# A change to a kernel

A Trainium2 kernel in raw Bass. Each change is traced through the code before it is run; then its result is given, and at the end why.

## The inputs

From the reference program:

~~~python
D_MODEL = 1024
BATCH = 1
SEQ = 512
DEPTH = 2
N_MIXERS = 2
N_A_LAYERS = (DEPTH + 1) // 2
N_B_LAYERS = DEPTH // 2
DA_HEADS = 8
DA_HEAD_DIM = 64
DA_V_DIM = 2 * DA_HEAD_DIM
Q_BLOCK = 128
REL_BUCKETS = 32
REL_MAX_EXACT = REL_BUCKETS // 2
REL_MAX_DIST = 128
SGU_CHUNK = 128
SGU_WIDTH = D_MODEL
SGU_GROUPS = 8
SGU_GROUP_DIM = SGU_WIDTH // SGU_GROUPS
D_FF = 2816
N_MOD = 9
EPS = 1e-6
NEG_INF = -1e30
DEPTH_2 = 1
N_HGRN_LAYERS = (DEPTH_2 + N_MIXERS - 1) // N_MIXERS
N_ATTN_LAYERS = (DEPTH_2 - 1 + N_MIXERS - 1) // N_MIXERS
HGRN_HEAD_DIM = 128
HGRN_HEADS = D_MODEL // HGRN_HEAD_DIM
HGRN_CHUNK = 64
ATTN_HEADS = 16
ATTN_HEAD_DIM = D_MODEL // ATTN_HEADS
DILATED_GROUPS = ((128, 1), (512, 4), (2048, 16))
N_GROUPS = len(DILATED_GROUPS)
ATTN_BLOCK = 128
MLP_HIDDEN = 4 * D_MODEL
NORM_EPS = 1e-6
_drawn_inputs = setup_inputs
def setup_inputs(seed=0):
    out = dict(first_inputs(seed))
    for name, value in second_inputs(seed + 1).items():
        if name != "x":
            out[name + "_2"] = value
    return out
def setup_inputs(seed=0):
    import zlib
    import numpy as np
    out = dict(_drawn_inputs(seed))
    spreads = {}
    factors = {'attn_q_norm': 3.355,
     'attn_k_norm': 4.014,
     'attn_lq2': 7.506,
     'attn_lk2': 5.257,
     'sgu_ln_g': 2.996,
     'sgu_ln_b': 8.0,
     'norm_mix_2': 3.493,
     'norm_mlp_2': 11.484,
     'norm_final_2': 8.091,
     'hgrn_out_norm_2': 14.789}
    for name, (base, spread) in spreads.items():
        noise = np.random.default_rng([zlib.crc32(name.encode()), seed]).standard_normal(out[name].shape)
        drawn = base * np.exp(spread * noise) if base else spread * noise
        out[name] = __import__('jax').numpy.asarray(drawn.astype(out[name].dtype))
    for name, factor in factors.items():
        out[name] = (out[name] * factor).astype(out[name].dtype)
    return out
~~~

## The kernel

This version passes the check below. Parts that the changes do not touch are left out, as marked.

~~~python
import math
from contextlib import ExitStack
import numpy as np
import concourse.bass as bass
from concourse import mybir
F32 = mybir.dt.float32
F32R = mybir.dt.float32r
I32 = mybir.dt.int32
ACT = mybir.ActivationFunctionType
ALU = mybir.AluOpType
P = 128
D = 1024
S = 512
DB = D // P
# ... lines 15 to 18 left out
MODB = N_MOD * DB
TW = 256
KB = 8
# ... lines 22 to 58 left out
class Op:
    def __init__(self, kind, wg=None, wu=None, w=None, layer=0, col=0, row=0, nb=0, kb=KB, ada=0, gate=None,
                 gain=None, shift=None, last=False, pre=None, early=0):
        self.kind, self.wg, self.wu, self.w, self.layer = kind, wg, wu, w, layer
        self.col, self.row, self.nb, self.kb, self.ada = col, row, nb, kb, ada
        self.gate, self.gain, self.shift, self.last, self.pre = gate, gain, shift, last, pre
        self.early, self.then, self.groups = early, None, None
# ... lines 66 to 70 left out
def make_plan():
# ... lines 72 to 84 left out
    for layer in range(2):
# ... lines 86 to 88 left out
        if layer == 0:
            ops.append(Op("attn"))
            ops.append(Op("down", w="attn_w_o", layer=0, row=0, kb=8, gate=(layer, 1), last=True, early=7))
# ... lines 92 to 98 left out
    ops.append(Op("down", w="hgrn_w_out_2", layer=0, row=0, kb=8, gate=None, last=True, early=6))
    ops.append(Op("norm", gain=("vec", V_NORM2 + 8), shift=None))
    for g in range(4):
        ops.append(Op("upsq", w="mlp_w1_2", layer=0, col=g * D))
        ops.append(Op("down", w="mlp_w2_2", layer=0, row=g * D, kb=8, gate=None, last=g == 3))
# ... lines 104 to 109 left out
    for op in ops:
# ... lines 111 to 117 left out
        elif op.kind == "adafin":
# ... lines 119 to 122 left out
            ups[-1].fin, ups[-1].sums, ups[-1].m0 = op.fin, done, DB * ada_block(done[0])[1]
            ms = [ada_block(g)[1] for g in done]
            op.m0, op.m1 = DB * ms[0], DB * (ms[-1] + 1)
# ... lines 126 to 133 left out
        elif op.kind in ("norm", "final"):
# ... lines 135 to 155 left out
def attn_sequence():
# ... lines 157 to 162 left out
    def unit_done(u):
# ... lines 164 to 166 left out
        if u % 2:
            convs.append(("conv", u // 2))
# ... lines 169 to 220 left out
HG_COL = {"g": 3 * D, "v": 2 * D, "f": D, "q": 0}
# ... lines 222 to 228 left out
def hgrn_sequence():
# ... lines 230 to 239 left out
    def unit_done(u):
# ... lines 241 to 243 left out
        if u % 2:
            convs.append(("conv", u // 2))
# ... lines 246 to 294 left out
def build_program(nc, ins, out):
    ops, T = make_plan()
    with ExitStack() as ctx:
# ... lines 298 to 301 left out
        x = sb("x", [P, DB * S])
        h_hi = sb("h_hi", [P, DB * S], F32R)
        h_lo = sb("h_lo", [P, DB * S], F32R)
        a_hi_t = sb("act_hi", [P, DB * S], F32R)
        a_lo_t = sb("act_lo", [P, DB * S], F32R)
        w_raw = sb("w_raw", [P, 2, KB, TW])
        w_hi_t = sb("w_hi_t", [P, 2, KB, TW], F32R)
        w_lo_t = sb("w_lo_t", [P, 2, KB, TW], F32R)
        scr = sb("scr", [P, 12288])
        hidden = sb("hidden", [P, 8 * S])
        sq = sb("sq", [P, 2, S])
        ssq = sb("ssq", [P, S])
        rstd = sb("rstd", [P, S])
        ident = sb("ident", [P, P])
        blk64 = sb("blk64", [P, P])
        ones = sb("ones", [P, P])
        vec = sb("vec", [P, V_COLS])
        mod = sb("mod", [P, 2, MODB])
        gain = sb("gain", [P, 2, 3, DB])
        half_gate = sb("half", [P, 2, 2, DB])
        cact = sb("cact", [P, DB])
        small = sb("small", [P, 64])
        eps_ones = sb("eps_ones", [P, P])
        eps_sq = sb("eps_sq", [P, 1])
        fold = sb("fold", [P, 32])
        ada_r = sb("ada_r", [P, 3 * 32])
        eps = small[:, 0:1]
        qk_gain = small[:, 1:3]
        sub_gain = small[:, 3:4]
        neg_lam = small[:, 4:5]
        one_lb = small[:, 8:16]
        lb = small[:, 16:24]
        stat = small[:, 24:64]
        def at_stat(n):
            return stat[:, 8 * (n % 3):8 * (n % 3) + 8]
        ps = [ctx.enter_context(nc.psum_tensor(f"bank{i}", [P, S], F32)) for i in range(8)]
        bias_rows = nc.dram_tensor("bias_rows", (HEADS, STRIP), F32).ap()
        bias_rep = nc.dram_tensor("bias_rep", (HEADS, P, STRIP), F32).ap()
# ... lines 340 to 349 stand in the diff
        root = [ps[6][:, 0:HS], ps[7][:, 0:HS]]
        H_BANK = (ps[4], ps[5], ps[2])
        pre_sq = scr[:, 0:2 * S].rearrange("p (b n) -> p b n", b=2)
        pre_ssq = scr[:, 2 * S:3 * S]
        pre_rstd = scr[:, 11648:11648 + S]
        vrow = hidden[:, 0:384].rearrange("p (g n) -> p g n", g=3)
        c_row = hidden[0:DB, 384:512]
        lam_in = hidden[:, 512:768]
        lam_mul = hidden[:, 1664:1792]
        b_table = hidden[0:BUCKETS + 1, 768:776]
        b_onehot = hidden[0:BUCKETS + 1, 1024:1024 + STRIP]
        b_strip = hidden[0:HEADS, 0:STRIP]
        X_BANK = (6, 7, 0, 1, 2, 3, 4, 0)
        fin_g = scr[:, 4096:8192].rearrange("p (k t) -> p k t", k=DB)
        FIN_BANK = (0, 1, 6, 4, 5, 0, 1, 6)
        fin_nat = scr[:, 0:4096].rearrange("p (t d) -> p t d", t=TB)
        at_v = scr[:, 0:2048].rearrange("p (b t n) -> p b t n", b=2, t=TB)
        at_qr = scr[:, 3072:3584]
        at_hn = scr[:, 3584:4096]
        at_bias = scr[:, 4096:8192].rearrange("p (h u) -> p h u", h=HEADS)
        at_qk = scr[:, 8192:12288].rearrange("p (b c h t) -> p b c h t", b=2, c=2, h=2)
        at_tr = hidden[:, 0:2048].rearrange("p (k t) -> p k t", k=TB)
        at_s = [hidden[:, 2048:3072].rearrange("p (c t) -> p c t", c=2),
                hidden[:, 3072:4096].rearrange("p (c t) -> p c t", c=2),
                scr[:, 2048:3072].rearrange("p (c t) -> p c t", c=2)]
        sg_v = scr[:, 0:4096].rearrange("p (t d) -> p t d", t=TB)
        sg_u = scr[:, 4096:8192]
        sg_ws = scr[:, 8192:9216].rearrange("p (g t) -> p g t", g=8)
        sg_bs = scr[:, 9216:10240]
        sg_g = vec[:, V_SG:V_SG + 8]
# ... lines 380 to 382 left out
        hg_v = scr[:, 0:1024].rearrange("p (t n) -> p t n", t=TB)
        hg_g = scr[:, 1024:2048].rearrange("p (h t) -> p h t", h=2)
        hg_f = scr[:, 2048:4096].rearrange("p (b t) -> p b t", b=2)
        hg_k = scr[:, 4096:6144].rearrange("p (b t) -> p b t", b=2)
        hg_q = scr[:, 6144:8192].rearrange("p (b t) -> p b t", b=2)
        hg_mask = scr[:, 8192:8192 + LEVELS * 64].rearrange("p (l t) -> p l t", l=LEVELS)
# ... lines 389 to 397 left out
        x_init = sem("x_init")
        ada_sh_in = [sem(f"ada_sh_in{i}") for i in range(2)]
        ada_sc_in = [sem(f"ada_sc_in{i}") for i in range(4)]
        ada_b_in = [sem(f"ada_b_in{i}") for i in range(4)]
# ... lines 402 to 411 left out
        xin = sem("xin")
# ... lines 413 to 415 left out
        init_p = sem("init_p")
# ... lines 417 to 479 left out
        def shift_col(op, kb):
            layer, i = op.shift
            m = 3 * i * DB + kb
            return mod[:, layer, m:m + 1]
        def gate_col(op, nb):
            layer, i = op.gate
            if i == 1:
                m = 5 * DB + nb
                return mod[:, layer, m:m + 1]
            return half_gate[:, layer, i // 2, nb:nb + 1]
        def blk(t, n):
            return t[:, bass.ds(n * S, S)] if not isinstance(n, int) else t[:, n * S:(n + 1) * S]
        def bcast(ap, dims):
            return bass.AP(tensor=ap.tensor, offset=ap.offset, ap=[list(ap.ap[0])] + dims)
        def tile_src(name, layer, row, kb):
            w = ins[name][layer]
            return w[row:row + kb * P, :].rearrange("(k p) n -> p k n", p=P)
        def last_square(n, kb, half):
            if n and half == 0:
                return ps[kb - 6][:, 0:HS]
            return sq[:, kb % 2, half * HS:half * HS + HS]
        n_tiles = T
        tile_kb = [KB] * T
        for op in ops:
            if op.kind == "down":
                tile_kb[op.t0:op.t0 + 4] = [op.kb] * 4
        rest0 = next(op.t0 for op in ops if op.kind == "hgrn") + 2
        def on_dve(t):
            return rest0 <= t < rest0 + HG_RESTS
        def pool_tiles(t):
            return t if t < rest0 else max(rest0, t - HG_RESTS)
# ... lines 511 to 516 stand in the diff
                if not skip_wait:
                    if on_dve(t - 2):
                        sp.wait_ge(w_rest, 4 * (t - 1 - rest0))
                    else:
                        sp.wait_ge(w_lo, 2 * pool_tiles(t - 1))
                sp.dma_start(w_raw[:, slot, 0:kb, :], src).then_inc(raw_in[slot], 16)
            def ada_step(s):
                layer, m = ada_block(s // 8)
                kb = s % 8
                sp.wait_ge(mod_ok, 1)
                if s >= 4:
                    sp.wait_ge(ada_ch, s - 3)
                sp.dma_start(ada_raw[:, s % 4, :], ins["ada_w"][layer][kb * P:(kb + 1) * P, m * D:(m + 1) * D])\
                  .then_inc(ada_in[s % 4], 16)
            rows = [("ada_b", 0, 0, 0, 72), ("ada_b", 1, 1, 0, 72)]
            r = 0
            for name in ("ln_ffn1", "ln_mix", "ln_ffn2", "ln_out"):
                for layer in range(2):
                    rows.append((name, layer, 2, r, 8))
                    r += 8
            for name in ("norm_mix_2", "norm_mlp_2", "norm_final_2", "hgrn_lower_bound_2", "hgrn_out_norm_2"):
                rows.append((name, None if name == "norm_final_2" else 0, 2, r, 8))
                r += 8
            rows.append(("attn_subln", 0, 2, r, 1))
            r += 1
            for name in ("sgu_ln_g", "sgu_ln_b"):
                rows.append((name, 0, 2, r, 8))
                r += 8
            def small_rows(k0, k1):
# ... lines 546 to 577 stand in the diff
            sp.dma_start(fold[:], ins["consts"][:, C_FOLD:C_FOLD + 32]).then_inc(pat_in, 16)
            for op in ops:
                if op.kind == "up":
                    wg = tile_src(op.wg, op.layer, 0, KB)
                    wu = tile_src(op.wu, op.layer, 0, KB)
                    first = op.t0 == 0
                    def pair(i):
                        weight(0, op.t0 + 2 * i, wg[:, :, bass.ds(i * TW + op.col, TW)])
                        weight(1, op.t0 + 2 * i + 1, wu[:, :, bass.ds(i * TW + op.col, TW)])
                    if not first:
                        pair(0)
                    for i in range(op.nb // 2):
                        steps = ada_steps(op, i) if op.ada else ()
                        if op.ada and op.wg == "ffn2_wg" and op.col == i == 0:
                            sp.wait_ge(x_upd, op.x0)
                        for s in steps[:RING - 1]:
                            ada_step(s)
                        if i + 1 < op.nb // 2:
                            pair(i + 1)
                        for s in steps[RING - 1:]:
                            ada_step(s)
                    if first:
                        sp.wait_ge(bias_sb, 2)
                        sp.dma_start(bias_rows, b_strip).then_inc(bias_d, 16)
                elif op.kind in ("down", "upsq"):
                    kb = op.kb if op.kind == "down" else KB
                    row = op.row if op.kind == "down" else 0
                    col = op.col if op.kind == "upsq" else 0
                    w = tile_src(op.w, op.layer, row, kb)
                    for i in range(0, 2):
                        for s in range(2):
                            weight(s, op.t0 + 2 * i + s, w[:, :, bass.ds(i * 2 * TW + (col + s * TW), TW)], kb)
                            if op.t0 == 8:
                                sp.wait_ge(bias_d, 16)
                                for hd in range(4 * i + 2 * s, 4 * i + 2 * s + 2):
                                    src = bass.AP(tensor=bias_rows.tensor, offset=hd * STRIP, ap=[[0, P], [1, STRIP]])
                                    sp.dma_start(bias_rep[hd], src).then_inc(bias_d, 16)
                elif op.kind == "attn":
                    w = tile_src("attn_w_qkv", 0, 0, KB)
                    for i in range(12):
                        if i == 2:
                            sp.wait_ge(x_upd, op.x0)
                            sp.wait_ge(bias_d, 16 * (1 + HEADS))
                            for hd in range(HEADS):
                                src = bass.AP(tensor=bias_rep.tensor, offset=hd * P * STRIP + P - 1,
                                              ap=[[STRIP - 1, P], [1, S]])
                                sp.dma_start(at_bias[:, hd, :], src).then_inc(bias_d, 16)
                        col = (i % 3) * D + (i // 3) * TW
                        weight(i % 2, op.t0 + i, w[:, :, bass.ds(col, TW)])
                elif op.kind == "sgu":
                    w = tile_src("sgu_w_in", 0, 0, KB)
                    for base, col in ((0, D), (4, 0)):
                        for i in range(0, 2):
                            for s in range(2):
                                weight(s, op.t0 + base + 2 * i + s,
                                       w[:, :, bass.ds(i * 2 * TW + (col + s * TW), TW)])
                elif op.kind == "hgrn":
                    w = tile_src("hgrn_w_in_2", 0, 0, KB)
                    for i, (kind, j) in enumerate(HG_TILES):
                        weight(i % 2, op.t0 + i, w[:, :, bass.ds(HG_COL[kind] + j * TW, TW)])
                elif op.kind == "final":
                    for tb in range(TB):
                        sp.wait_ge(fin_a, tb + 1)
                        sp.wait_ge(fin_c, tb + 1)
                        sp.dma_start(out[0, tb * P:(tb + 1) * P, :], fin_nat[:, tb, :]).then_inc(out_d, 16)
                    sp.wait_ge(out_d, 16 * TB)
        @block.gpsimd
        def _(pool):
            for t in range(n_tiles):
                for hf in range(0 if on_dve(t) else 2):
                    k = half_rows(t, hf)
                    pool.wait_ge(w_hi, 2 * t + hf + 1)
                    nc.gpsimd.tensor_tensor(w_lo_t[:, t % 2, k], w_raw[:, t % 2, k], w_hi_t[:, t % 2, k].bitcast(F32),
                                            ALU.subtract).then_inc(w_lo, 1)
        def natural_out(act, op, dst, func, conv):
            for t in range(4):
                for tb in range(TB):
                    act.wait_ge(blk_mm, 2 * (op.t0 + t) + tb // 2 + 1)
                    act.activation(dst[:, tb, t * TW:(t + 1) * TW], ps[NAT_BANKS[t % 2][tb]][:, 0:TW], func)\
                       .then_inc(nat_ev, 1)
                conv(t % 2, op.t0 + 2 + t)
        def attn_act(act, op, conv, inverse_root):
# ... lines 660 to 673 left out
            for step in attn_sequence():
# ... lines 675 to 679 left out
                elif step[0] == "conv":
                    t = op.t0 + step[1] + 2
                    conv(t % 2, t)
# ... lines 683 to 721 left out
        def hgrn_act(act, op, conv, inverse_root):
            act.dma_start(hg_mask, ins["consts"][:, C_MASK:C_MASK + LEVELS * 64]
# ... lines 724 to 745 left out
            for step in hgrn_sequence():
# ... lines 747 to 751 left out
                elif step[0] == "conv":
                    t = op.t0 + step[1] + 2
                    conv(t % 2, t)
# ... lines 755 to 785 left out
        def _(act):
            def conv_half(slot, t, hf):
# ... lines 788 to 792 left out
                act.copy(w_hi_t[:, slot, k], w_raw[:, slot, k]).then_inc(w_hi, 1)
            def conv(slot, t):
                if t < n_tiles:
                    for hf in range(2):
                        conv_half(slot, t, hf)
            def conv_at(slot, t0, i, step):
                conv(slot, t0 + step * i)
# ... lines 800 to 806 left out
                        act.wait_ge(pre_ssq_done, 5 * npre + max(1, kb - 2))
                    act.activation(pre_sq[:, kb % 2, :], blk(x, kb), ACT.Square, scale=vec[:, pre + kb:pre + kb + 1])\
                       .then_inc(pre_sq_done, 1)
            def square_half(n, kb, half, x_count, pre=None, npre=0):
                cols = slice(half * HS, half * HS + HS)
                act.wait_ge(x_upd, x_count)
                act.wait_ge(ssq_done, 9 * n + kb - 2)
                act.activation(last_square(n, kb, half), blk(x, kb)[:, cols], ACT.Square).then_inc(sq_done, 1)
                if pre is not None:
                    act.wait_ge(pre_ssq_done, 5 * npre + kb - 2)
                    act.activation(pre_sq[:, kb % 2, cols], blk(x, kb)[:, cols], ACT.Square,
                                   scale=vec[:, pre + kb:pre + kb + 1]).then_inc(pre_sq_done, 1)
            lns = [0]
            def inverse_root(dst, src, bias, scale, done):
                act.activation(dst, src, ACT.Ln, bias=bias, scale=scale).then_inc(ln_ok, 1)
                lns[0] += 1
                act.wait_ge(ln_ok, lns[0])
                act.activation(dst, dst, ACT.Exp, scale=-0.5).then_inc(done, 1)
            def gained(op, kb, cols):
                act.activation(fin_g[:, kb, cols], blk(x, kb)[:, cols], ACT.Copy, scale=gain_col(op, kb))\
                   .then_inc(fin_x, 1)
            def root_half(n, half, pre):
                act.wait_ge(ssum_mm, 2 * n + half + 1)
                inverse_root(root[half], root[half], eps if pre is None else eps_sq[:], 1.0 / D, root_ok)
            def h_high(op, half, kb):
                k = 8 * half + kb
                act.wait_ge(h_t, op.h0 + k + 1)
                src = h_tmp[k % 3]
                dst = blk(h_hi, kb)[:, half * HS:half * HS + HS]
                if op.shift:
# ... lines 837 to 842 stand in the diff
            act.preload_act_table_set("natural_log_exp_and_others")
            for i, name in enumerate(("attn_lq1", "attn_lk1", "attn_lq2", "attn_lk2")):
                src = bass.AP(tensor=ins[name].tensor, offset=0, ap=[[0, P], [1, 64]])
                act.dma_start(lam_in[:, 64 * i:64 * i + 64], src).then_inc(small_in, 16)
            for i, name in enumerate(("attn_q_norm", "attn_k_norm")):
                for comp in range(2):
                    act.dma_start(qk_gain[64 * comp:64 * comp + 64, i:i + 1],
                                  ins[name][0].rearrange("(p n) -> p n", n=1)).then_inc(small_in, 16)
            act.dma_start(b_onehot, ins["onehot"]).then_inc(small_in, 16)
            act.dma_start(b_table[0:BUCKETS, :], ins["rel_bias"]).then_inc(small_in, 16)
            def x_block(kb):
                act.wait_ge(init_p, 2 + kb)
                act.copy(blk(x, kb), ps[X_BANK[kb]][:]).then_inc(x_init, 1)
            act.wait_ge(xin, 16)
            for tb in range(TB):
                act.activation(x[:, tb * D:(tb + 1) * D], x_nat[:, tb, :], ACT.Square,
                               accum_out=stat[:, 8 + tb:9 + tb]).then_inc(sq_done, 1 if tb < TB - 1 else 7)
            act.wait_ge(sq_done, 10)
            for kb in range(DB):
                x_block(kb)
            pres = 0
            for op in ops:
                nxt = op.t0 + 2
                if op.kind in ("norm", "final"):
                    late = op.down
                    if late is None:
                        act.wait_ge(ssum_mm, 2)
                        act.activation(ps[6][:], ps[6][:], ACT.Ln, bias=eps, scale=1.0 / D).then_inc(ln_ok, 1)
                        lns[0] += 1
                        act.wait_ge(ln_ok, lns[0])
                        act.activation(ps[6][:], ps[6][:], ACT.Exp, scale=-0.5).then_inc(root_ok, 2)
                        conv(0, 0)
                        for kb in range(DB):
# ... lines 876 to 878 left out
                            if kb == 3:
                                conv(1, 1)
# ... lines 881 to 884 left out
                    if op.kind == "final":
                        for half in range(2):
# ... lines 887 to 890 left out
                            inverse_root(stat[:, 2 * half:2 * half + 2], ps[7][:, 2 * half:2 * half + 2], eps, 1.0 / D,
# ... lines 892 to 916 left out
                        if kb == 1:
                            conv_half(t % 2, t, 0)
                        elif kb == 4:
                            conv_half(t % 2, t, 1)
                    if op.pre:
                        act.wait_ge(pre_mm, pres + 1)
                        inverse_root(pre_rstd, ps[3][:], eps, 1.0 / D, pre_root)
                        pres += 1
                    if op.then != "attn":
                        act.preload_act_table(ACT.Sigmoid if op.then == "hgrn" else ACT.Silu)
                elif op.kind == "up":
                    for i in range(0, op.nb // 2):
                        conv_at(0, nxt, i, 2)
                        for b in range(2):
                            act.wait_ge(blk_mm, 4 * i + (2 * (op.t0 + 1) + b + 1))
                            act.activation(blk(hidden, 4 + (2 * i + b) % 4), ps[b][:], ACT.Silu).then_inc(act1, 1)
                        for b in range(2):
                            act.wait_ge(v_done, 2 * i + (op.v0 + b + 3))
                            act.activation(blk(a_hi_t, 2 * i + b), ps[2 + b][:], ACT.Copy).then_inc(a_hi_s, 1)
                        conv_at(1, nxt + 1, i, 2)
                elif op.kind == "upsq":
                    for i in range(0, 2):
                        for s in range(2):
                            for m in (2 * s, 2 * s + 1):
                                act.wait_ge(blk_mm, 4 * i + (2 * op.t0 + m + 1))
                                act.activation(blk(hidden, 4 * i + m), ps[m][:], ACT.Relu).then_inc(act1, 1)
                                act.wait_ge(v_done, 4 * i + (op.v0 + m + 3))
                                act.activation(blk(a_hi_t, 4 * i + m), ps[m][:], ACT.Copy).then_inc(a_hi_s, 1)
                            conv_at(s, nxt + s, i, 2)
                elif op.kind == "down":
# ... lines 947 to 960 stand in the diff
                            square_half(op.n0, kb, 0, op.x0 + kb + 1, op.pre, pres)
                            if op.then == "final":
                                gained(ops[-1], kb, slice(0, HS))
                elif op.kind == "attn":
                    attn_act(act, op, conv, inverse_root)
                elif op.kind == "sgu":
                    act.wait_ge(h_lo_s, op.h0)
                    act.dma_start(sg_wn, ins["sgu_w_s"][0].rearrange("g t s -> t g s")).then_inc(mix_d, 16)
                    act.dma_start(sg_mask, ins["consts"][:, C_CAUSAL:C_CAUSAL + P]).then_inc(mix_d, 16)
                    act.dma_start(sg_bs, bass.AP(tensor=ins["sgu_b_s"].tensor, offset=0, ap=[[0, P], [1, D]]))\
                       .then_inc(mix_d, 16)
                    natural_out(act, op, sg_v, ACT.Gelu, conv)
                    for n in range(8):
                        t = 4 + n // 2
                        act.wait_ge(blk_mm, 2 * (op.t0 + t) + n % 2 + 1)
                        act.activation(blk(sg_u, n), ps[n % 4][:], ACT.Gelu).then_inc(sg_ge, 1)
                        if n % 2:
                            conv(t % 2, nxt + t)
                        if n == 1:
                            act.wait_ge(sg_st, TB)
                            var = stat[:, 0:2 * TB].rearrange("p (t c) -> p t c", c=2)[:, :, 1]
                            act.activation(stat[:, 8:12], var, ACT.Sqrt, bias=eps).then_inc(sg_rt, 1)
                        for g in SG_MIX.get(n, ()):
                            act.wait_ge(sg_go, g + 1)
                            act.copy(blk(a_hi_t, g), sq[:, g % 2, :]).then_inc(a_hi_s, 1)
                elif op.kind == "hgrn":
                    hgrn_act(act, op, conv, inverse_root)
        def v_scratch(small_t):
            return small_t[:, 5:6]
        def attn_dve(dve, op, link):
# ... lines 991 to 1032 left out
        def hgrn_dve(dve, op, link):
# ... lines 1034 to 1076 left out
            for step in hgrn_sequence():
                if step[0] == "rest":
# ... lines 1079 to 1081 left out
                    dve.tensor_tensor(w_lo_t[:, t % 2, rows], w_raw[:, t % 2, rows],
# ... lines 1083 to 1113 left out
        def _(dve):
# ... lines 1115 to 1194 left out
            def derive_gain(layer, i, ln):
                m = (3 * i + 1) * DB
                dve.scalar_tensor_tensor(gain[:, layer, i, :], mod[:, layer, m:m + DB], 1.0,
                                         vec[:, V_LN + 16 * i + 8 * layer:V_LN + 16 * i + 8 * layer + DB],
                                         ALU.add, ALU.mult)
            def derive_half(layer, i):
                m = (3 * i + 2) * DB
                dve.tensor_scalar(half_gate[:, layer, i // 2, :], mod[:, layer, m:m + DB], 0.5, None, ALU.mult)
# ... lines 1203 to 1225 left out
            def row_a(kb):
                dve.wait_ge(ada_sh_in[kb // 4], 16)
                dve.wait_ge(ada_sc_in[kb // 2], 16)
                row(ada_a_acc, ada_a[:, kb, :], kb, kb)
            def row_b(kb):
                dve.wait_ge(ada_b_in[kb // 2], 16 * 2)
                row(ada_b_acc, ada_b[kb // 2][:, kb % 2, :], kb, KB + kb)
# ... lines 1233 to 1236 left out
            def first_mod(k0, bank):
                def half(ap):
                    return ap.rearrange("p (a b) -> p a b", b=DB)[:, :, k0:k0 + 4]
                link(dve.tensor_tensor(half(mod[:, 0, 0:2 * DB]), half(ps[bank][:, 0:2 * DB]),
                                       half(vec[:, V_ADA[0]:V_ADA[0] + 2 * DB]), ALU.add))
                return dve.scalar_tensor_tensor(gain[:, 0, 0, k0:k0 + 4], mod[:, 0, DB + k0:DB + k0 + 4], 1.0,
# ... lines 1243 to 1259 left out
            dve.wait_ge(x_init, DB)
            dve.memset(stat[:, 0:1], 0.0).then_inc(x_upd, DB)
# ... lines 1262 to 1289 left out
            for kb in range(4, DB):
# ... lines 1291 to 1308 left out
            def scale_x(op, kbs):
                for kb in kbs:
                    dve.scalar_tensor_tensor(blk(x, kb), blk(x, kb), vec[:, op.pre + kb:op.pre + kb + 1],
                                             pre_rstd, ALU.mult, ALU.mult).then_inc(x_upd, 1)
            pres, pre_norm = 0, None
            for op in ops:
                if op.kind == "norm":
# ... lines 1316 to 1320 left out
                    order = [(half, kb) for half in range(2) for kb in range(DB)]
# ... lines 1322 to 1332 left out
                    if op.pre:
                        dve.wait_ge(pre_root, pres + 1)
                        pres += 1
                        pre_norm = op
                        if op.then != "up":
                            scale_x(op, range(DB))
                elif op.kind == "final":
                    for half in range(2):
                        x_half(op.down, 6 + half, 1)
                        ssq_half(op.n0, 6 + half, 1)
                        dve.wait_ge(root_ok, 2 * op.n0 + half + 1)
                        for tb in (2 * half, 2 * half + 1):
                            dve.wait_ge(fin_t, (2, 4, 7, 8)[tb])
                            dve.tensor_scalar(fin_nat[:, tb, S:2 * S], ps[FIN_BANK[2 * tb + 1]][:],
                                              stat[:, tb:tb + 1], None, ALU.mult).then_inc(fin_c, 1)
                elif op.kind == "adafin":
                    names = {1: ("g", 0), 2: ("h", 0), 4: ("g", 1), 7: ("g", 2), 8: ("h", 2)}
                    derive = [names[m] for _, m in map(ada_block, op.groups) if m in names]
                    ada_fin(op.layer, op.m0, op.m1, op.fin, derive)
                elif op.kind == "up":
                    for i in range(0, op.nb // 2):
                        if op.t0 == 0 and i == 1:
                            dve.wait_ge(bias_sb, 1)
                            dve.tensor_scalar(b_strip[:, 0:S], ps[6][0:HEADS, :], -1.0, None, ALU.mult)
                            dve.tensor_scalar(b_strip[:, S:STRIP], ps[5][0:HEADS, 0:P], -1.0, None, ALU.mult)\
                               .then_inc(bias_sb, 1)
                        for s in ada_steps(op, i) if op.ada else ():
                            ada_step(s)
                        for b in range(2):
                            dve.wait_ge(act1, 2 * i + (op.v0 + b + 1))
                            dve.wait_ge(blk_mm, 4 * i + (2 * (op.t0 + 1) + b + 1))
                            dve.tensor_tensor(ps[2 + b][:], blk(hidden, 4 + (2 * i + b) % 4), ps[2 + b][:],
                                              ALU.mult).then_inc(v_done, 1)
                        for b in range(2):
                            dve.wait_ge(a_hi_s, 2 * i + (op.a0 + b + 1))
# ... lines 1368 to 1374 stand in the diff
                            for m in (2 * s, 2 * s + 1):
                                dve.wait_ge(act1, 4 * i + (op.v0 + m + 1))
                                dve.tensor_tensor(ps[m][:], blk(hidden, 4 * i + m), ps[m][:], ALU.mult)\
                                   .then_inc(v_done, 1)
                                dve.wait_ge(a_hi_s, 4 * i + (op.a0 + m + 1))
                                dve.tensor_tensor(blk(a_lo_t, 4 * i + m), ps[m][:],
                                                  blk(a_hi_t, 4 * i + m).bitcast(F32), ALU.subtract)\
                                   .then_inc(a_lo_s, 1)
                elif op.kind == "down":
                    for nb in range(6 if op.last else DB):
                        dve.wait_ge(blk_mm, 2 * op.t0 + nb + 1)
                        xb = blk(x, nb)
                        acc = ps[nb if op.early and nb < 4 else 4 + nb % 2]
                        if op.gate:
                            ins_ = dve.scalar_tensor_tensor(xb, acc[:], gate_col(op, nb), xb, ALU.mult, ALU.add)
                        else:
                            ins_ = dve.tensor_tensor(xb, acc[:], xb, ALU.add)
                        ins_.then_inc(x_upd, 1)
                        if op.last and nb:
                            ssq_add(op.n0, nb - 1, op.pre, pres)
                    if op.last:
                        ssq_add(op.n0, 5, op.pre, pres)
                        for kb in (6, 7):
                            x_half(op, kb, 0)
                            ssq_half(op.n0, kb, 0)
                elif op.kind == "attn":
                    attn_dve(dve, op, link)
                elif op.kind == "sgu":
                    for tb in range(TB):
                        v = sg_v[:, tb, :]
# ... lines 1405 to 1455 left out
        def attn_pe(pe, op, first, unit_part, v_part, w_half):
# ... lines 1457 to 1464 left out
            for step in attn_sequence():
# ... lines 1466 to 1468 left out
                elif step[0] == "gemm":
# ... lines 1470 to 1477 left out
                    else:
                        if u % 2 == h == 0:
                            w_half(t, 0)
                        mm = v_part(bank[:, h * TW:(h + 1) * TW], t % 2, 2 * (u % 2) + h, t if u % 2 == h == 0 else None)
# ... lines 1482 to 1539 left out
        def hgrn_pe(pe, op, npre, first, unit_part, v_part, w_half):
            for step in hgrn_sequence():
# ... lines 1542 to 1544 left out
                elif step[0] == "gemm":
# ... lines 1546 to 1553 left out
                    if HG_TILES[u // 2][0] == "v":
                        if u % 2 == h == 0:
                            w_half(t, 0)
                        mm = v_part(bank[:, h * TW:(h + 1) * TW], t % 2, 2 * (u % 2) + h, t if u % 2 == h == 0 else None)
# ... lines 1558 to 1632 left out
        def _(pe):
# ... lines 1634 to 1679 left out
            def nat_unit(slot, half_, banks, tile=None):
                for tb in (2 * half_, 2 * half_ + 1):
                    for kb in range(KB):
# ... lines 1683 to 1685 left out
                        dst = ps[banks[tb]][:, 0:TW]
# ... lines 1687 to 1746 left out
            def first_nat(op, slot, norm):
                for half in range(2):
                    for kb in range(KB):
# ... lines 1750 to 1754 left out
                        for tb in (2 * half, 2 * half + 1):
                            tok = slice(kb * S + tb * P, kb * S + (tb + 1) * P)
                            dst = ps[NAT_BANKS[0][tb]][:, 0:TW]
# ... lines 1758 to 1761 left out
            def ada_sum(op, q):
                n = DB * len(op.sums)
                if q == 0:
                    pe.wait_ge(mod_ok, op.fin - 1)
                    pe.wait_ge(ada_red, op.sums[-1] + 1)
                part = ada_r[:, 0:4 * n].rearrange("p (n q) -> p q n", q=4)[:, q, :]
                mm = pe.matmul(ps[7][32 * q:32 * q + 32, op.m0:op.m0 + n], fold[:], part, start=True, stop=True)
                if q == 3:
                    mm.then_inc(ada_mm, 1)
            pe.wait_ge(c_in, 16 * 2)
            pe.transpose(ps[5][:, 496:496 + DB], c_row, ident[0:DB, 0:DB]).then_inc(init_p, 1)
            def first_ada(c):
                pe.wait_ge(ada_pe_in[c], 16)
                m = 4 * c
                for b in range(2):
                    for kb in range(KB):
                        mm = pe.matmul(ps[3 if c else 5][:, m + b:m + b + 1], ada_pe[c][:, kb, b * P:(b + 1) * P],
                                       cact[:, kb:kb + 1], start=kb == 0, stop=kb == KB - 1)
                if c == 0:
                    mm.then_inc(ada_pe_ok, 1)
            def first_sums(bank, acc, ms):
                for b, m in enumerate(ms):
                    mm = pe.matmul(ps[bank][:, m:m + 1], acc[:, b * P:(b + 1) * P], ones[:, 0:1], start=True, stop=True)
                return mm
            def start_units(op):
                w_half(op.t0, 0)
                for kb in range(KB):
                    if kb == 4:
                        pe.wait_ge(ada_dv_ok, 2 * KB)
                        first_sums(3, ada_b_acc, (6, 7, 12, 13, 14, 15)).then_inc(ada_mm, 1)
                        w_half(op.t0, 1)
                    pe.wait_ge(h_lo_s, 2 * kb + 2)
                    for b in range(2):
                        mm = product(ps[b][:], w_hi_t[:, 0, kb, b * P:(b + 1) * P], w_lo_t[:, 0, kb, b * P:(b + 1) * P],
# ... lines 1796 to 1803 stand in the diff
            for db in range(DB):
                if db == DB - 1:
                    pe.wait_ge(x_init, 3)
                for tb in range(TB):
                    mm = pe.transpose(ps[X_BANK[db]][:, tb * P:(tb + 1) * P], x_nat[:, tb, db * P:(db + 1) * P], ident[:])
                mm.then_inc(init_p, 1)
            pe.wait_ge(init_d, 1)
            pe.wait_ge(ssq_done, 9)
            pe.matmul(ps[6][:], ones[:], ssq[:], start=True, stop=True).then_inc(ssum_mm, 2)
            pe.wait_ge(cst_in, 16 * 18)
            pe.wait_ge(x_init, 4)
            for grp, (c0, n) in enumerate(((0, 72), (128, 72), (V_LN, V_COLS - V_LN))):
                mm = pe.transpose(ps[1][:, c0:c0 + n], vrow[0:n, grp, :], ident[0:n, 0:n])
# ... lines 1817 to 1822 stand in the diff
                    norm = op
                    npre += op.pre is not None
                elif op.kind == "up":
                    for i in range(0, op.nb // 2):
                        if op.t0 == 0 and i == 1:
                            pe.wait_ge(pat_in, 16 * 2)
                            pe.wait_ge(small_in, 16 * 10)
                            pe.matmul(ps[6][0:HEADS, :], b_table, b_onehot[:, 0:S], start=True, stop=True)
                            pe.matmul(ps[5][0:HEADS, 0:P], b_table, b_onehot[:, S:STRIP], start=True, stop=True)\
                              .then_inc(bias_sb, 1)
                        elif op.t0 == 0 and i == 2:
                            pe.wait_ge(bias_sb, 2)
                        for s in range(2):
                            t = op.t0 + 2 * i + s
                            if norm.pre and i == 0 and s == 1 and op.col == 0:
                                pe.wait_ge(pre_root, npre)
                            if i == s == 0 and op.col == 0:
                                pe.wait_ge(v_done, op.v0 + 2)
                                if op.t0 == 0:
                                    start_units(op)
                                    continue
                                w_half(t, 0)
                                first_units(op, 0, norm, npre - 1)
                                continue
                            for b in range(2):
                                if s == 0:
                                    pe.wait_ge(v_done, 2 * i + (op.v0 + b + 1))
                                elif 2 * i + op.a0 + b > 1:
                                    pe.wait_ge(a_lo_s, 2 * i + (op.a0 + b - 1))
                                unit(ps[2 * s + b][:], s, b, h_hi, h_lo, tile=None if b else t,
                                     sums=op if op.ada and s == b == 1 and i == op.nb // 2 - 1 else None)
# ... lines 1854 to 1865 left out
                elif op.kind == "down":
                    a0 = op_operand(op)
                    for i in range(0, 2):
                        for s in range(2):
# ... lines 1870 to 1886 left out
                            if op.early and i == 0:
                                w_half(t, 1)
                                for kb in range(op.early, KB):
# ... lines 1890 to 1962 left out
INPUTS = [
    "x", "c", "rel_bias", "ada_w", "ada_b", "ln_ffn1", "ffn1_wg", "ffn1_wu", "ffn1_wd", "ln_mix", "ln_ffn2",
# ... lines 1965 to 1969 left out
def kernel(**inputs):
# ... lines 1971 to 1980 left out
    out = nc.dram_tensor("out", (1, S, D), F32, kind="ExternalOutput").ap()
# ... lines 1982 to 1984 left out
~~~

## The check

Each version is built for the chip and then run in the instruction-level simulator with its race detector on. The run must end, and the outputs must be finite and agree with the reference within bounds. A version can fail by a data race, a semaphore race, a deadlock, NaN or inf, wrong values, a read of memory that it has not written, or a refusal by the build. The simulator fills memory that was never written with NaN and refuses most reads of bytes that still belong to an earlier tile. The race detector takes semaphore waits and drains, with what follows from them, as order. Queue order serves between TensorE's matmuls and transposes, except in the row-tile case below; on another engine it does not order a compute instruction's write after an earlier compute instruction's read, whatever the distance. It also counts as data races, when nothing orders them, two engines on one PSUM bank and 32-partition quadrant, reads included; two matmuls from different row tiles of one tiling mode into one bank and quadrant; and two Pool instructions in which different Q7 cores both read or both write the same 16 partitions, the cores being counted from each operand's start partition. A wait on an engine's compute instruction covers its earlier compute instructions. Most reads of SBUF or PSUM bytes last written under another tensor's name are refused, padding included.

## Change 1, to the kernel above

~~~diff
--- before.py
+++ after.py
@@ -340,10 +340,10 @@
         ada_acc = scr[:, 0:4096].rearrange("p (g n) -> p g n", g=4)
         ada_t = scr[:, 8192:9216]
         ada_raw = scr[:, 4096:8192].rearrange("p (s n) -> p s n", s=4)
-        ada_pe = [w_raw[:, 1], scr[:, 8192:10240].rearrange("p (k n) -> p k n", k=KB)]
+        ada_pe = [w_raw[:, 1], scr[:, 6144:8192].rearrange("p (k n) -> p k n", k=KB)]
         ada_a = scr[:, 0:6144].rearrange("p (k n) -> p k n", k=KB)
         ada_a_acc = hidden[:, 2560:3328]
-        ada_b = [scr[:, c:c + 1536].rearrange("p (k n) -> p k n", k=2) for c in (6144, 10240, 0, 1536)]
+        ada_b = [scr[:, c:c + 1536].rearrange("p (k n) -> p k n", k=2) for c in (8192, 9728, 0, 1536)]
         ada_b_acc = hidden[:, 3328:4096]
         x_nat = scr[:, 8192:12288].rearrange("p (t d) -> p t d", t=TB)
         h_tmp = [ps[4][:, 0:HS], ps[5][:, 0:HS], ps[2][:, 0:HS]]
@@ -511,6 +511,13 @@
         def half_rows(t, hf):
             return slice(4, tile_kb[t]) if hf else slice(0, 4)
         block = ctx.enter_context(nc.Block())
+        first_w = ins["ada_w"][0].rearrange("(k p) n -> p k n", p=P)
+        def first_rows(eng, q0):
+            eng.dma_start(ada_a[:, 2 * q0:2 * q0 + 4, 0:TW], first_w[:, 2 * q0:2 * q0 + 4, TW:2 * TW])\
+               .then_inc(ada_sh_in[q0 // 2], 16)
+            for q in (q0, q0 + 1):
+                eng.dma_start(ada_a[:, 2 * q:2 * q + 2, TW:3 * TW], first_w[:, 2 * q:2 * q + 2, D:D + 2 * TW])\
+                   .then_inc(ada_sc_in[q], 16)
         @block.sync
         def _(sp):
             def weight(slot, t, src, kb=KB, skip_wait=False):
@@ -546,32 +553,23 @@
                 for name, layer, grp, r0, n in rows[k0:k1]:
                     src = ins[name] if layer is None else ins[name][layer]
                     sp.dma_start(vrow[r0:r0 + n, grp, :], src.rearrange("(r n) -> r n", n=P)).then_inc(cst_in, 16)
-            first_w = ins["ada_w"][0].rearrange("(k p) n -> p k n", p=P)
             def first_chunk(c):
                 sp.dma_start(ada_pe[c], first_w[:, :, 2 * c * TW:(2 * c + 1) * TW]).then_inc(ada_pe_in[c], 16)
             sp.dma_start(c_row, ins["c"][0].rearrange("(r n) -> r n", n=P)).then_inc(c_in, 16)
             sp.dma_start(ident[:], ins["consts"][:, 0:P]).then_inc(c_in, 16)
             first_chunk(0)
-            sp.dma_start(x_nat, ins["x"][0].rearrange("(t p) d -> p t d", p=P)).then_inc(xin, 16)
-            for q in range(4):
-                if q % 2 == 0:
-                    sp.dma_start(ada_a[:, 2 * q:2 * q + 4, 0:TW], first_w[:, 2 * q:2 * q + 4, TW:2 * TW])\
-                      .then_inc(ada_sh_in[q // 2], 16)
-                sp.dma_start(ada_a[:, 2 * q:2 * q + 2, TW:3 * TW], first_w[:, 2 * q:2 * q + 2, D:D + 2 * TW])\
-                  .then_inc(ada_sc_in[q], 16)
+            first_rows(sp, 0)
+            first_chunk(1)
             small_rows(0, len(rows))
             weight(0, 0, tile_src("ffn1_wg", 0, 0, KB)[:, :, 0:TW], skip_wait=True)
             for q in range(4):
-                if q == 1:
+                if q == 0:
                     sp.wait_ge(init_p, 9)
                     sp.wait_ge(sq_done, 4)
-                if q >= 2:
+                elif q >= 2:
                     sp.wait_ge(ada_dv_ok, 2 * q - 2)
                 sp.dma_start(ada_b[q][:, :, 0:TW], first_w[:, 2 * q:2 * q + 2, 3 * TW:4 * TW]).then_inc(ada_b_in[q], 16)
-                sp.dma_start(ada_b[q][:, :, TW:3 * TW], first_w[:, 2 * q:2 * q + 2, D + 2 * TW:2 * D])\
-                  .then_inc(ada_b_in[q], 16)
-                if q == 1:
-                    first_chunk(1)
+                sp.dma_start(ada_b[q][:, :, TW:3 * TW], first_w[:, 2 * q:2 * q + 2, D + 2 * TW:2 * D])                  .then_inc(ada_b_in[q], 16)
             sp.wait_ge(ada_pe_ok, 1)
             weight(1, 1, tile_src("ffn1_wu", 0, 0, KB)[:, :, 0:TW], skip_wait=True)
             sp.dma_start(blk64[:], ins["consts"][:, P:2 * P]).then_inc(pat_in, 16)
@@ -837,6 +835,8 @@
                     act.activation(dst, src, ACT.Identity, bias=shift_col(op, kb)).then_inc(h_hi_s, 1)
                 else:
                     act.copy(dst, src).then_inc(h_hi_s, 1)
+            act.dma_start(x_nat, ins["x"][0].rearrange("(t p) d -> p t d", p=P)).then_inc(xin, 16)
+            first_rows(act, 2)
             act.preload_act_table(ACT.Silu)
             act.wait_ge(init_p, 1)
             act.activation(cact[:], ps[5][:, 496:496 + DB], ACT.Silu).then_inc(init_a, 1)
@@ -947,14 +947,14 @@
                     if op.last:
                         act.preload_act_table_set("natural_log_exp_and_others")
                     for t in range(3 if op.last else 4):
-                        if op.early:
-                            conv(t % 2, nxt + t)
+                        if op.early and t == 0:
+                            conv(0, nxt)
                         if op.last:
                             for b in range(2):
                                 square(op.n0, 2 * t + b, op.x0 + 2 * t + b + 1, op.pre, pres)
                                 if op.then == "final":
                                     gained(ops[-1], 2 * t + b, slice(0, S))
-                        if not op.early:
+                        if not (op.early and t == 0):
                             conv(t % 2, nxt + t)
                     if op.last:
                         for kb in (6, 7):
@@ -1368,7 +1368,7 @@
                             dve.tensor_tensor(blk(a_lo_t, 2 * i + b), ps[2 + b][:],
                                               blk(a_hi_t, 2 * i + b).bitcast(F32), ALU.subtract).then_inc(a_lo_s, 1)
                         if pre_norm and op.t0 == pre_norm.t0:
-                            scale_x(pre_norm, (2 * i, 2 * i + 1))
+                            scale_x(pre_norm, range(3 * i, min(3 * i + 3, DB)))
                 elif op.kind == "upsq":
                     for i in range(0, 2):
                         for s in range(2):
@@ -1796,8 +1796,6 @@
                                      blk(h_hi, kb), blk(h_lo, kb), kb == 0, kb == KB - 1)
                         if kb == KB - 1:
                             mm.then_inc(blk_mm, 1)
-                    if kb == 3:
-                        first_ada(1)
             pe.wait_ge(init_a, 1)
             first_ada(0)
             pe.wait_ge(xin, 16)
@@ -1817,6 +1815,8 @@
             mm.then_inc(init_p, 1)
             pe.wait_ge(ada_dv_ok, KB)
             first_sums(5, ada_a_acc, (2, 3, 8, 9, 10, 11)).then_inc(first_mm, 1)
+            pe.wait_ge(x_init, DB)
+            first_ada(1)
             norm, npre = None, 0
             for op in ops:
                 if op.kind == "norm":
~~~

### Trace

1. The hunks in order.
- Views: `ada_pe[1]` moves from scr 8192:10240 to scr 6144:8192. `ada_b` moves from bases (6144, 10240, 0, 1536) to (8192, 9728, 0, 1536), each 2x768 = 1536 columns.
- `first_w` and a new `first_rows(eng, q0)` at block level: one 256-column load on `ada_sh_in[q0 // 2]`, two 512-column loads on `ada_sc_in[q]`.
- SP: the x_nat load leaves, `first_rows(sp, 0)` and `first_chunk(1)` come in, the wait on init_p 9 and sq_done 4 moves from q == 1 to q == 0, and the late `first_chunk(1)` goes.
- ACT prologue: x_nat load, then `first_rows(act, 2)`.
- ACT down: conv order for t = 1, 2, 3 of early ops.
- DVE: `scale_x` blocks per trip go from 2 to 3.
- PE: `first_ada(1)` moves from kb == 3 of `start_units` to after `first_sums(5, ...)`, with a wait on x_init DB.

2. Scratch map at the start. ada_a is 0:6144 (8 x 768). ada_pe[1] is 6144:8192 (8 x 256 = 2048). x_nat is 8192:12288. These three are disjoint, so their loads may run together. ada_b[0] is 8192:9728 and ada_b[1] is 9728:11264, both inside x_nat; ada_b[2] is 0:1536 and ada_b[3] is 1536:3072, inside ada_a. `pre_rstd` at 11648 is clear of these. `ada_t` (8192:9216) and `ada_raw` (4096:8192) belong to the later steps.

3. ada_b[0] and [1] over x_nat. Readers of x_nat are the PE transposes and the ACT Squares. The eight transpose groups each `.then_inc(init_p, 1)` after the first increment from c_row, so init_p 9 covers all eight. Squares add 1, 1, 1 and 7 to sq_done: `1 if tb < TB - 1 else 7`; value 4 cannot be met before the fourth completes, since three give 3. No other increment of sq_done precedes. Both writes follow the wait at q == 0, and q == 1 follows on the same queue. The overlay closes.

4. ada_b[2] and [3] over ada_a: q = 2 waits `ada_dv_ok, 2`, q = 3 waits 4. ada_b[2] covers ada_a rows kb 0 and 1 (768 each), ada_b[3] rows 2 and 3. If row kb adds one to ada_dv_ok, the rows are consumed by then, and these waits are unaltered; the `row` helper is left out. `row_b` awaits `ada_b_in[kb // 2], 16 * 2`, two loads each, still two.

5. Semaphore counts of `first_rows`. SP: q0 = 0 gives ada_sh_in[0] += 16, covering kb 0..3, ada_sc_in[0] and [1]. ACT: q0 = 2 gives rows 4..7 on ada_sh_in[1], with ada_sc_in[2], [3]. `row_a(kb)` waits `ada_sh_in[kb // 4]` at 16 and `ada_sc_in[kb // 2]` at 16. Each semaphore gets one load, so 16 means landed. Slices: `2*q0:2*q0+4` for q0 = 2 is 4:8. These match.

6. Is the ACT issue order dangerous? ACT issues x_nat before `preload_act_table`, and PE waits `xin, 16`. ACT's own Square waits `xin, 16`. Sources are DRAM inputs and nothing earlier uses scr. A DMA from ACT is HWDGE; plain copies need no more. `first_rows` is defined at the outer level and uses `eng.dma_start`, the same form as the existing act loads. ada_a and TW are in scope. Legal.

7. `first_chunk(1)` on SP writes scr 6144:8192 at the start with `.then_inc(ada_pe_in[1], 16)`; `first_ada(1)` does `pe.wait_ge(ada_pe_in[c], 16)`. No wait is needed before the write since nothing uses those bytes earlier. Who writes them afterward while PE still reads? `ada_raw` spans 4096:8192, written by SP in `ada_step` after `mod_ok, 1`. Formerly the chunk's bytes (8192:10240) met `ada_t` instead. mod_ok 1 needs the first modulation whole. first_ada(1) writes ps[3] columns 4 and 5, and its consumer for kb 4..7 awaits ada_mm from `first_sums(3, ...)`, issued by PE later than first_ada(1). PE completes in order, so ada_mm covers first_ada(1). That mod_ok follows this is in left-out lines, but the `for kb in range(4, DB)` part runs off the second first_mod. fin_g, at_bias come far later.

8. PSUM of `first_ada(1)`: bank 3, columns m = 4, 5. Who else touches bank 3 now? X_BANK = (6, 7, 0, 1, 2, 3, 4, 0): db = 5 transposes x into ps[3] columns 0:512. ACT's x_block(5) copies ps[3] out and adds to x_init. The new `pe.wait_ge(x_init, DB)` waits for all eight copies, so bank 3 is free before the matmuls. Can ACT reach x_init 8 without PE? x_block(kb) needs init_p 2 + kb, at most 9, all incremented by then in PE order (the transposes precede). PE's later vrow transposes and `first_sums(5, ...)` do not feed ACT's x_blocks. `sq_done` 10 comes from ACT itself. No cycle there.

9. Cycle through PE: first_sums(5) awaits `ada_dv_ok, KB`, meaning eight row_a. Those need ACT's and SP's loads and cact (init_a). ada_pe_in[1] is issued early on SP. DVE at that time may be waiting on x_init DB, `dve.wait_ge(x_init, DB)`, which ACT satisfies. No step depends on first_ada(1) before it. SP's chain: q = 0 awaits init_p 9, which the PE gives before anything that awaits ada_b. small_rows are ahead of that wait, so cst_in is fed. Free of a hang.

10. Accumulation state in bank 3. first_ada(1) opens column 4 with start kb == 0, stops at kb 7, then column 5. Then `first_sums(3, ada_b_acc, (6, 7, 12, ...))` in other columns with start=True and stop=True. A start clears written-bits over the bank (the Trainium skill, PSUM page), but not data; all groups in bank 3 are complete before the next opens, so nothing is lost. Formerly first_ada(1) fell before first_sums also. Between, does anything overwrite bank 3? start_units uses ps[0] and ps[1] (`ps[b]`). h_tmp uses ps[4], ps[5], ps[2]; root uses 6, 7. `first_mod(k0, bank)` for bank 3 reads columns 0:2*DB, then 4..7 and 12..15: columns 4, 5 from first_ada, 6, 7, 12..15 from first_sums. Nothing in the printed part writes bank 3 until the up trip's ps[2 + b], after h is done. Closed.

11. Does anything on another engine read bank 3 while first_ada(1) writes it? Only x_block(5), covered by the wait, and first_mod(4, 3), which awaits ada_mm. The DVE waits between are left out but ada_mm is the only signal for first_sums(3).

12. ada_b_acc, ada_a_acc are in hidden and unaltered. Removed waits: the old q == 0 write at 6144 was unguarded; now guarded. The old first_chunk(1) sat after q == 1 waits; now no overlay with x_nat. Does `ada_pe[1]` overlap ada_a's tail 6144? ada_a ends at 6144 exclusive. Clean.

13. ada_b[0] at 8192:9728 against DVE's scratch: `ada_t` = 8192:9216 is a DVE scratch of ada_step. Question: does `row` use ada_t while ada_b[0] is live? Before, 8192:10240 was held by ada_pe[1] until `first_ada(1)` in start_units, after or during row_b; a use of ada_t by `row` would have spoilt that chunk too, or x_nat while PE read it. So row does not use it in the passing kernel. Later ada_step follows row_b on DVE.

14. Down conv order. Old early: conv before squares for t = 0..3. New: conv(0, nxt) at t = 0, others after the squares. For op.last, range is 3, so conv(0), squares 0,1; squares 2,3, conv(1, nxt+1); squares 4,5, conv(0, nxt+2). Non-early ops already convert after squares, so conv set is the same: one per t, since `not (op.early and t == 0)` excludes only t = 0. w_hi is counted in order 2t + hf, kept. Could the squares deadlock on a conv delayed? Squares for blocks 2, 3 await x_upd of blocks 2, 3, which come from tile t0+1 of the down, already converted by the prior op's last convs (nxt = t0 + 2). Squares 4, 5 need tile t0+2, converted at t = 0. Squares at kb 6, 7 need t0+3, converted at t = 1. The early op's first PE pass uses kb below 7 or 6 of i == 0 tiles, t0 and t0+1. Fine. conv(0, nxt+2) is a next op's tile and needs w_raw slot release, the same as for non-early.

15. scale_x in the up: range(3*i, min(3*i+3, 8)): i = 0 gives 0,1,2; 1 gives 3,4,5; 2 gives 6,7; i = 3 gives range(9, 8), empty. Total 8, x_upd count kept provided nb // 2 is at least 3; the old form needed 4. x is read by the next down. Before the first scale, `dve.wait_ge(pre_root, pres+1)` passed. Do other engines read x during the up? h was formed earlier by DVE's own reads, and PE's uses are of h. Squares of the pre-norm are before pre_root. Blocks are independent, so moving block 2 one trip earlier meets no reader.

16. Weighing. Each overlay closes by a named wait, and no fault appeared. The riskiest new access is first_ada(1) writing bank 3 after the x transposes, closed by `pe.wait_ge(x_init, DB)`; next is SP's ada_raw over 6144:8192, closed through mod_ok in partly unseen lines. The forecast is a pass, the residual doubt lying in the left-out DVE waits.

Verdict before the run: it passes the check (chance of passing: 80 in 100).

### Result

The version passed the check. It also gave the right result on a Trainium2 chip.

## Why change 1 passed

A near version failed with a data race:

~~~text
PsumBankConflict: PSUM bank conflict (core 0): PE WRITE(bank3) and the earlier Activation READ(bank3) both use PSUM bank 3, partitions 0-31, and nothing orders them: the earlier instruction is Activation instruction #25 and engine PE is only synchronized with Activation instructions through #23.
Prior Instruction I-1780 : ACT TensorCopy wait:S[init_p]>=7 out=[dt.float32@x_set+2560:[[4096, 128], [1, 512]]] in=[dt.float32@bank3_set:[[512, 128], [1, 512]]]  update:S[x_init]++1
[cut]
~~~

From that version to this one:

~~~diff
--- before.py
+++ after.py
@@ -1816,4 +1816,5 @@
             pe.wait_ge(ada_dv_ok, KB)
             first_sums(5, ada_a_acc, (2, 3, 8, 9, 10, 11)).then_inc(first_mm, 1)
+            pe.wait_ge(x_init, DB)
             first_ada(1)
             norm, npre = None, 0
~~~

The easiest break is `first_ada(1)` in its new place on PE. It writes `ps[3]`, columns 4 and 5, right after `first_sums(5, ...)`. `X_BANK = (6, 7, 0, 1, 2, 3, 4, 0)` puts the transposed x block 5 in the same bank, and ACT copies it out in `x_block(5)`.

Before this point the printed PE waits on the copies reach only `pe.wait_ge(x_init, 4)`, which covers blocks 0 to 3. `pe.wait_ge(x_init, DB)` requires all eight, so the read of bank 3 is over before the matmuls write it.

The near version lacks that one line. Its message names ACT instruction #25, waiting `init_p` >= 7 and writing x from offset 2560: 2 + 5 and 5 x 512, hence `x_block(5)`. PE was synchronized only through #23, two copies earlier, which is `x_block(3)` and fits the wait for 4. The named pair is that read and a PE write to bank 3, partitions 0-31.

The deciding rule, that two engines on one bank and quadrant need an order, is in the check, the message and the Trainium skill's PSUM page, which has hardware raise `PSUM_COLLISION` for such pairs. The near version on a chip: not run.

The trace in hindsight. The forecast was right. Step 8 decided it: it found x block 5 in bank 3, ACT's copy as reader, and the added wait as closure.

Steps 1 and 14 are false in a count: "conv order for t = 1, 2, 3" and "conv before squares for t = 0..3". Squares are issued only under `op.last`, where the loop is `range(3 if op.last else 4)`, so t runs 0 to 2 and the order changes for 1 and 2.

Step 15 is incomplete: it names block 2, but blocks 2, 4, 5, 6 and 7 each move one trip earlier.

Steps 4, 7 and 13 rested on left-out lines: `row`'s increment, what precedes `mod_ok`, and use of `ada_t`. The pass settles these for the checker; the chip run gave the right result.

To carry over. When a matmul moves earlier in the PE queue, list who last used its PSUM bank, and check that PE's waits before the new place reach that very read, not only an earlier one of the same series.
